# A change to a kernel

A Trainium2 kernel in raw Bass. Each change is traced through the code before it is run; then its result is given, and at the end why.

## The inputs

From the reference program:

~~~python
D_MODEL = 1024
BATCH = 1
SEQ = 256
DEPTH = 2
DEC_BATCH = 8
DEC_SEQ = 1
PAST_LEN = 256
PAGE_SIZE = 128
N_A_LAYERS = DEPTH // 2
N_B_LAYERS = DEPTH - N_A_LAYERS
N_DENSE = (DEPTH + 1) // 2
N_MOE = DEPTH // 2
GLA_HEADS = 4
GLA_KEY_DIM = D_MODEL // 2
GLA_VAL_DIM = D_MODEL
GLA_DK = GLA_KEY_DIM // GLA_HEADS
GLA_DV = GLA_VAL_DIM // GLA_HEADS
GLA_GATE_RANK = 16
GLA_GATE_NORM = 16.0
GLA_CHUNK = 64
GLA_IN_DIM = 2 * GLA_KEY_DIM + 2 * GLA_VAL_DIM + GLA_GATE_RANK
SB_HEADS = 16
SB_HEAD_DIM = D_MODEL // SB_HEADS
SB_QBLOCK = 128
SB_BIAS_INIT = -7.0
D_FF = 2816
N_EXPERTS = 8
TOP_K = 2
D_FF_EXPERT = 3584
EPS = 1e-6
kernel_name = "yoco_gla_stickbreaking_adaln_decoder_step"
~~~

The reference program's inputs, by name, type and shape:

~~~text
x_prompt: float32 [1, 256, 1024]
x_sample: float32 [8, 1, 1024]
cache_k: float32 [20, 128, 16, 64]
cache_v: float32 [20, 128, 16, 64]
state_gla: float32 [1, 8, 4, 128, 256]
page_table: int32 [8, 2]
c_prompt: float32 [1, 1024]
c_sample: float32 [8, 1024]
ada_w: float32 [2, 1024, 6144]
ada_b: float32 [2, 6144]
norm_mix: float32 [2, 1024]
norm_ffn: float32 [2, 1024]
gla_w_in: float32 [1, 1024, 3088]
gla_w_gate2: float32 [1, 16, 512]
gla_b_gate: float32 [1, 512]
gla_norm: float32 [1, 256]
gla_w_out: float32 [1, 1024, 1024]
kv_norm: float32 [1024]
kv_ada_w: float32 [1024, 2048]
kv_ada_b: float32 [2048]
kv_w: float32 [1024, 2048]
sb_w_q: float32 [1, 1024, 1024]
sb_b: float32 [1, 16]
sb_w_out: float32 [1, 1024, 1024]
ffn_w_gate_up: float32 [1, 1024, 5632]
ffn_w_down: float32 [1, 2816, 1024]
moe_w_router: float32 [1, 1024, 8]
moe_b_router: float32 [1, 8]
moe_w_gate_up: float32 [1, 8, 1024, 7168]
moe_w_down: float32 [1, 8, 3584, 1024]
final_norm: float32 [1024]
final_ada_w: float32 [1024, 2048]
final_ada_b: float32 [2048]
~~~

## The kernel

This version passes the check below. Parts that the changes do not touch are left out, as marked.

~~~python
from contextlib import ExitStack
import concourse.bass as bass
from concourse import mybir
ALU = mybir.AluOpType
ACT = mybir.ActivationFunctionType
AX = mybir.AxisListType
F32 = mybir.dt.float32
F32R = mybir.dt.float32r
U32 = mybir.dt.uint32
I32 = mybir.dt.int32
P = 128
D = 1024
KC = D // P
# ... lines 14 to 16 left out
TT = 3
TOK = [P, P, NB]
NC9 = 1 + NB
STRIP = 32
# ... lines 21 to 27 left out
FF, FE, NE = 2816, 3584, 8
# ... lines 29 to 39 left out
CAP = 96
ROUNDS = 3
OUT = D // (ROUNDS + 1)
ROUNDS_AT = (3, 3, 2, 3, 3, 3, 3, 2)
CAP_AT = [STRIP * r for r in ROUNDS_AT]
LIGHT = [p for p in range(len(ROUNDS_AT)) if ROUNDS_AT[p] == 2]
E_RING = 6
TILE = 4096
MIX0, FFN0, MIX1, KV, FFN1, FINAL = range(6)
# ... lines 49 to 52 left out
ROOT_NO = {MIX0: 0, FFN0: 1, MIX1: 2, FFN1: 3, FINAL: 4}
SHIFT = {MIX0: 0, FFN0: 24, KV: 96, MIX1: 48, FFN1: 72, FINAL: 112}
SCALE = {MIX0: 8, FFN0: 32, KV: 104, MIX1: 56, FFN1: 80, FINAL: 120}
GAIN = {MIX0: 0, FFN0: 16, KV: 32, MIX1: 8, FFN1: 24, FINAL: 40}
GATE = {MIX0: 16, FFN0: 40, MIX1: 64, FFN1: 88}
# ... lines 58 to 64 stand in the diff
BESIDE_STATES = {1: 8, 3: 9}
# ... lines 66 to 70 left out
ADA_NEEDED = {m: parts_before(n) for m, n in {MIX0: 4, FFN0: 10, MIX1: 18, KV: 22, FFN1: 26, FINAL: 32}.items()}
# ... lines 72 to 87 left out
LAST_IN = [max(n for n, s in enumerate(SLOT_AT) if s == slot) for slot in OLD_SLOTS]
# ... lines 89 to 91 left out
DOWN_CHUNKS = (4, 4, 4, 4, 3, 3, 3, 3)
# ... lines 93 to 99 stand in the diff
SAMPLES_AT = 18
WORK = 13 * 1024 + 96
WORK3 = WORK - 3 * P - SH
SPLIT = [t for t in STREAM if t[0] not in ("k_cache", "v_cache", "ada")]
UNIT_AT = {t: 4 * n for n, t in enumerate(SPLIT)}
# ... lines 105 to 123 left out
def build(nc, A, O, cap=CAP):
    y_prompt, y_sample, k_prompt, v_prompt, gla_prompt, k_sample, v_sample, gla_sample = O
    ctx = ExitStack()
    with ctx:
# ... lines 128 to 143 left out
        mod = sb("mod", [P, P, NC9])
        gain = sb("gain", [P, 6, KC, NC9])
# ... lines 146 to 154 left out
        ident = sb("ident", [P, P])
        ones = sb("ones", [P, P])
        neg_after = sb("neg_after", [P, P])
        before = sb("before", [P, P])
# ... lines 159 to 167 left out
        psum = ctx.enter_context(nc.psum_tensor("psum", [P, 8 * 512], F32))
        pb = [psum[:, i * 512:(i + 1) * 512] for i in range(8)]
# ... lines 170 to 265 left out
        size_key = st_sb(stage, "size_key", [P, NE])
# ... lines 267 to 273 left out
        is_at = st_sb(stage, "is_at", [P, NE, NE])
        by_pair = st_sb(stage, "by_pair", [P, NE, NE])
# ... lines 276 to 284 left out
        h_tok = st_sb(stage, "h_tok", [P, TT, D])
# ... lines 286 to 288 left out
        token_r = st_sb(stage, "token_r", [P, TT, 2], F32R)
        row_from = st_sb(stage, "row_from", [P, NE], U32)
        x_tok = st_sb(stage, "x_tok", [P, 2, D])
# ... lines 292 to 294 left out
        picks = st_sb(routing, "picks", [P, NE * TT, CAP], F32R)
# ... lines 296 to 298 left out
        xe = st_sb(gathered, "xe", [P, KC, CAP])
# ... lines 300 to 309 left out
        last_kept = y_g[0:KC, 0:3 * P]
# ... lines 311 to 322 left out
        S = {}
# ... lines 324 to 427 left out
        def rows(w, lo, n, c0=0, c1=D):
            return w[lo:lo + n * P, c0:c1].rearrange("(k p) c -> p k c", p=P)
        @block.sync
        def _(eng):
# ... lines 432 to 493 left out
                    eng.dma_start(cols8(dst), rows(w, 0, KC, c, c + 512)).then_inc(landing, 16)
# ... lines 495 to 502 stand in the diff
                eng.dma_start(to, src).then_inc(e_loaded[j], 16)
# ... lines 504 to 513 left out
        def _(eng):
            eng.memset(ones[:], 1.0).then_inc(S["consts"], 1)
            eng.memset(ident[:], 0.0).then_inc(S["consts"], 1)
# ... lines 517 to 537 left out
            for g in range(STRIPS):
                lo = g * STRIP
                eng.tensor_copy(of_sample[lo:lo + STRIP, :], ident[lo:lo + STRIP, lo + STRIP - NB:lo + STRIP]).then_inc(S["consts"], 1)
# ... lines 541 to 573 left out
            eng.tensor_copy(ident_r[:], ident[:]).then_inc(S["att_consts"], 1)
# ... lines 575 to 577 left out
            for g in range(STRIPS):
                lo, at0 = g * STRIP, g % 2 * 2 + g // 2
                eng.wait_ge(S["att_consts"], 4 + 2 * g)
                eng.tensor_copy(own[lo:lo + STRIP, :],
                                ident[lo:lo + STRIP, lo + g % 2 * 8:lo + g % 2 * 8 + 8]).then_inc(S["att_consts"], 1)
# ... lines 583 to 596 left out
            for t, outs in ((0, (k_prompt, v_prompt)), (1, (k_prompt, v_prompt)), (2, (k_sample, v_sample))):
                for s, o in enumerate(outs):
                    flat = o.rearrange("b s h d -> (b s) (h d)")
                    lo = t * P if t < 2 else 0
                    eng.dma_start(flat[lo:lo + TOK[t], :],
                                  kvtok[0:TOK[t], t, s * D:(s + 1) * D]).then_inc(S["kv_stored"], 16)
            def expert_rows(e):
# ... lines 604 to 615 stand in the diff
                    expert_rows(e)
            with eng.Else():
                for t in range(TT):
                    eng.wait_ge(S["y_kept"], 2 * t + 2)
                    dst_y = (y_prompt[0, t * P:(t + 1) * P, :] if t < 2 else y_sample.rearrange("b s d -> (b s) d"))
                    eng.dma_start(dst_y, ytok[0:TOK[t], t, :]).then_inc(S["y_stored"], 16)
# ... lines 622 to 627 left out
        def _(eng):
# ... lines 629 to 643 left out
            def ada_turn(i):
                if i != LAST_OF[i]:
                    return
                part = PART_OF[i]
                eng.wait_ge(S["ada_copied"], part + 1)
                for j in range(4):
                    last = eng.transpose(part_bank(i)[:, j * P:(j + 1) * P], ada_row[:, part % 2, j * P:(j + 1) * P], ident[:])
                last.then_inc(S["ada_turned"], 1)
# ... lines 652 to 661 left out
            def ada_whole(i):
                landed(eng, "ada", i)
                ada_strips(i, 0)
                ada_strips(i, 1)
            def ada_behind(m):
                eng.wait_ge(S["ada_kept"], parts_before(BEHIND_SUMS[m][0]))
# ... lines 668 to 672 left out
            def ada(lo, hi, ends=False):
                for u in range(lo, hi):
                    i, j = u // 4, u % 4
                    if j == 0 and i >= 1 and i in ADA_STARTS:
                        eng.wait_ge(S["ada_kept"], parts_before(i))
                    elif j == 0 and i >= 2 and i == FIRST_OF[i]:
                        eng.wait_ge(S["ada_kept"], parts_before(i - 1))
# ... lines 680 to 691 left out
            eng.transpose(pb[4][:, P:P + VEC_B], h[0:VEC_B, 1, 0:P], ident[0:VEC_B, 0:VEC_B]).then_inc(S["vec_turned"], 1)
# ... lines 693 to 704 left out
            eng.wait_ge(S["ada_kept"], 1)
# ... lines 706 to 714 left out
            eng.wait_ge(S["ada_kept"], 2)
# ... lines 716 to 719 left out
            def free_bank(n):
                if n >= 4:
                    who, value = empt[n - 4]
                    eng.wait_ge(S[who], value)
# ... lines 724 to 727 left out
            def project(kind, n_tiles, m, first=0, then=None):
                for i in range(first, n_tiles):
                    for js in ((0, 1, 2), (3,)) if i == 0 and m in (IN_FFN, IN_Q) else ((0,), (1,), (2,), (3,)):
# ... lines 731 to 733 left out
                        for k in range(KC):
                            if i == 0 and 0 in js:
                                if k == 0 and m in SHORT_IN:
                                    eng.wait_ge(S["hsl_ready"], SHORT_IN.index(m) + 1)
# ... lines 738 to 874 left out
            eng.wait_ge(S["ada_kept"], parts_before(10))
# ... lines 876 to 882 left out
            for i in range(11):
                if i in BESIDE_UP:
                    eng.wait_ge(S["ada_kept"], parts_before(BESIDE_UP[i]))
# ... lines 886 to 916 left out
            eng.wait_ge(S["ada_kept"], parts_before(22))
# ... lines 918 to 920 left out
            def behind_kv(i):
                if i in TURN_AFTER:
                    if TURN_AFTER[i] == 0:
                        eng.wait_ge(S["ada_kept"], parts_before(22))
# ... lines 925 to 1018 left out
            project("sb_out", 2, IN_SB_OUT)
# ... lines 1020 to 1027 stand in the diff
                    eng.wait_ge(S["h_tok_kept"], i - 1)
                for j in range(4):
                    last = eng.transpose(pb[6 + i % 2][0:TOK[t], j * P:(j + 1) * P], h[:, 4 * a + j, t * P:t * P + TOK[t]], ident[:])
                last.then_inc(S["h_tok_turned"], 1)
            eng.wait_ge(S["hs_ready"], FFN1 + 1)
            for k in range(KC):
# ... lines 1034 to 1046 stand in the diff
                n = TOK[t]
                to = pb[5][0:n, t * NE:(t + 1) * NE]
                eng.matmul(to, before[0:n, 0:n], chosen[0:n, t, :], start=True, stop=t == 0)
                for s in range(t):
                    eng.matmul(to, ones[:, 0:n], chosen[:, s, :], start=False, stop=s == t - 1)
            for t in range(TT):
# ... lines 1053 to 1082 stand in the diff
                            last = eng.transpose(pb[bank0 + a][:, k * CAP:k * CAP + n], xe_rows[0:n, (4 * a + k) * P:(4 * a + k + 1) * P],
                                                 ident[0:n, 0:n])
                        last.then_inc(S["xe_turned"], 1)
                def up_rounds(outs, tokens, j, k, width, first, stop, behind=None):
                    pieces = expert_cols(j, k, 0, 4 * width).rearrange("p (c s i) -> p c s i", c=4, s=4)
                    for r in ((0, 2, 1) if behind else range(len(outs))):
                        if behind and r == 1:
                            eng.wait_ge(S["y_e_kept"], behind)
# ... lines 1091 to 1105 left out
                def light_rounds(outs, tokens, j, k, width, first, stop):
# ... lines 1107 to 1109 left out
                            last = eng.matmul(outs[r][s * STRIP:(s + 1) * STRIP, :], tokens[:, s % 2 * STRIP:(s % 2 + 1) * STRIP], w,
                                              start=first and r == 0, stop=stop, skip_group_check=True)
# ... lines 1112 to 1126 stand in the diff
                        for t in range(TT):
                            n = TOK[t]
                            last = eng.matmul(pb[5][0:CAP, e:e + 1], picks[0:n, e * TT + t, :].bitcast(F32), gate_tok[0:n, t, e:e + 1],
                                              start=t == 0, stop=t == TT - 1)
                    last.then_inc(S["weights_found"], 1)
# ... lines 1132 to 1137 stand in the diff
                        last = eng.matmul(pb[TOKEN_BANKS[0][k // 4]][:, k % 4 * P:(k % 4 + 1) * P], ident[0:KC, k:k + 1].to_broadcast([KC, P]),
                                          last_kept[:, n * P:(n + 1) * P], start=True, stop=True)
                    last.then_inc(S["row_spread"], 1)
                def place_tokens(e, p):
                    n = CAP_AT[p]
# ... lines 1143 to 1148 stand in the diff
                            last = eng.matmul(pb[TOKEN_BANKS[t][c]], place[0:n, p % 2, t * P:(t + 1) * P],
                                              y_of[p][0:n, c * 512:(c + 1) * 512], start=p == PLACED_IN[e][0], stop=p == PLACED_IN[e][-1])
# ... lines 1151 to 1159 left out
                def last_samples():
                    n = CAP_AT[-1]
                    eng.wait_ge(S["y_e_kept"], NE + 1)
# ... lines 1163 to 1166 left out
                def last_tokens(t):
                    n = CAP_AT[-1]
                    eng.wait_ge(S["x_final"], 3 + t)
                    eng.wait_ge(S["y_g_kept"], 2)
                    for c in range(2):
# ... lines 1172 to 1181 stand in the diff
                    for j in range(PER_E):
                        if j < UP_TILES:
                            half, s, tile = j // (2 * HALF_TILES), j % (2 * HALF_TILES) // HALF_TILES, j % HALF_TILES
                            if j == 0 and e == LIGHT[0] + 1:
                                eng.wait_ge(S["samples_added"], 1)
                            if tile == 0 and s == 0 and e + half >= 1:
                                eng.wait_ge(S["e_silu"], 2 * e + half)
                            if tile == 0 and s == 1 and e + half >= 1:
# ... lines 1190 to 1195 stand in the diff
                            for n in range(2):
                                k = 2 * tile + n
                                last = up_rounds(outs, xe[:, k, :], j, n, width, k == 0, k == KC - 1,
                                                 behind=e if j == 0 and n == 0 and e == LIGHT[0] + 1 else None)
                        else:
# ... lines 1201 to 1203 left out
                            if i == 0 and e >= 1:
                                eng.wait_ge(S["y_e_kept"], e)
# ... lines 1206 to 1208 left out
                            for k in range(DOWN_CHUNKS[i]):
                                c = sum(DOWN_CHUNKS[:i]) + k
                                if e in LIGHT:
                                    last = light_rounds(down_outs(e), at[:, c, :], j, k, OUT, c == 0, c == FEC - 1)
                                else:
                                    last = rounds(down_outs(e), at[:, c, :], j, k, OUT, c == 0, c == FEC - 1, opens=(0, 2))
                        last.then_inc(S["tile_used"], 1)
# ... lines 1216 to 1225 stand in the diff
                            if j == PLACE_AT[p]:
                                place_tokens(e, p)
                        if e in LIGHT and j == SAMPLES_AT:
# ... lines 1229 to 1235 left out
                for k in range(KC):
# ... lines 1237 to 1243 stand in the diff
                    last = eng.transpose(pb[4][0:NE, t * P:t * P + n], logit[0:n, t, :], ident[0:n, 0:n])
# ... lines 1245 to 1292 left out
        def _(eng):
            steps = [0]
            def link(ins):
                steps[0] += 1
                ins.then_inc(S["act_step"], 1)
                eng.wait_ge(S["act_step"], steps[0])
            def split(m, late=False):
# ... lines 1300 to 1307 left out
                if kind == "gla_out" and i == 0 and m % UNITS in S_UNITS:
                    eng.wait_ge(S[f"s0_moved{S0 + 2 * S_UNITS.index(m % UNITS)}"], 32)
                eng.copy(unit(w_hi, kind, m, ks), quarter(slot(kind, i), kind, m % 4, ks)).then_inc(S["hi_ready"], 1)
# ... lines 1311 to 1317 left out
            eng.copy(c_pad[:, :, 0:NC9], pb[5][:, 0:P].rearrange("p (k c) -> p k c", c=16)[:, :, 0:NC9]).then_inc(S["c_kept"], 1)
            def ada_copy(i):
# ... lines 1320 to 1325 left out
                eng.copy(ada_row[:, part % 2, :], part_bank(i)).then_inc(S["ada_copied"], 1)
# ... lines 1327 to 1343 left out
            def high_part(k):
# ... lines 1345 to 1347 left out
                eng.activation(hh[:, k, 0:TP], x_scaled[:, k, 0:TP], ACT.Identity, bias=mod[:, SHIFT[MIX0] + k, 0:1],
                               scale=gain[:, MIX0, k, 0:1]).then_inc(S["hh_ready"], 1)
# ... lines 1350 to 1355 left out
            eng.copy(hh[:, :, TP:T], h[:, :, TP:T]).then_inc(S["hsh_ready"], 1)
# ... lines 1357 to 1362 left out
            def norm(m, splits=True, during=(), after=None):
# ... lines 1364 to 1376 left out
                if m in SHORT:
                    eng.wait_ge(S["hs_ready"], m + 1)
                    eng.copy(hh[:, :, TP:T], h[:, :, TP:T]).then_inc(S["hsh_ready"], 1)
                    for k in range(KC):
                        eng.wait_ge(S["scaled"], m * KC + k + 1)
                        eng.activation(hh[:, k, 0:TP], h[:, k, 0:TP], ACT.Identity,
                                       bias=mod[:, SHIFT[m] + k, 0:1]).then_inc(S["hh_ready"], 1)
# ... lines 1384 to 1388 left out
                for k in range(KC + 1):
                    if k < KC:
                        eng.wait_ge(S["scaled"], m * KC + k + 1)
                        eng.activation(h[:, k, 0:TP], h[:, k, 0:TP], ACT.Identity, bias=mod[:, SHIFT[m] + k, 0:1],
                                       scale=gain[:, m, k, 0:1]).then_inc(S["h_ready"], 1)
                    if splits and k >= 1:
# ... lines 1395 to 1397 left out
                        eng.copy(hh[:, k - 1, :], h[:, k - 1, :]).then_inc(S["hh_ready"], 1)
# ... lines 1399 to 1423 left out
            def keep_v(t):
# ... lines 1425 to 1427 left out
                eng.copy(ktok[:, t, :], pb[6]).then_inc(S["v_kept"], 1)
            for i in range(24):
# ... lines 1430 to 1443 left out
                if i == 22:
                    eng.wait_ge(S["kvs_turned"], 1)
                    eng.copy(rows_kv, pb[7][:, 0:3 * P]).then_inc(S["kvs_kept"], 1)
# ... lines 1447 to 1466 left out
            for b in range(NB):
                if b in BESIDE_STATES:
                    ada(4 * BESIDE_STATES[b], 4 * BESIDE_STATES[b] + 4)
                if b in (4, 6):
                    t = b // 6
                    eng.wait_ge(S["o_gated"], 2 * t + 2)
                    eng.copy(by_half(hh, t), by_half(h, t)).then_inc(S["o_hi"], 1)
# ... lines 1474 to 1482 left out
            eng.copy(hh[:, :, TP:T], h[:, :, TP:T]).then_inc(S["hh_ready"], KC)
# ... lines 1484 to 1489 left out
            for i in range(FFC + 1):
# ... lines 1491 to 1498 left out
                if i >= 1:
                    eng.wait_ge(S["kept_dve"], empt[BLOCK_AT["ffn_up", 2 * i - 2]][1])
                    eng.copy(act_hi[:, i - 1, :], act32[:, (i - 1) % 2, :]).then_inc(S["act_hi_ready"], 1)
# ... lines 1502 to 1509 left out
            eng.copy(qs_tok[:, 512:D], pb[5][0:NB, :]).then_inc(S["qs_kept"], 1)
            def keep_kv(i):
                t, q = TURNS[i]
                eng.wait_ge(S["kv_turned"], i + 1)
                eng.copy(kvtok[0:TOK[t], t, q * 512:(q + 1) * 512], pb[6 + i % 2][0:TOK[t], :]).then_inc(S["kv_kept"], 1)
            for i in range(16):
                eng.copy(kvq[:, i, :], block("kv", i)).then_inc(S["kept_act"], 1)
# ... lines 1517 to 1534 left out
            for g in range(G + 1):
# ... lines 1536 to 1540 left out
                if g >= 1:
                    eng.wait_ge(S["pv_done"], g)
                    eng.copy(hh[:, g - 1, 0:TP], pb[4][:, 0:TP]).then_inc(S["hh_ready"], 1)
# ... lines 1544 to 1555 left out
            eng.copy(hh[:, :, TP:T], rows_s).then_inc(S["os_hi"], 1)
# ... lines 1557 to 1561 left out
            eng.copy(lg8[:], pb[4][0:NE, 0:T]).then_inc(S["lg_kept"], 1)
            def keep_h_tok(i):
                t, a = i // 2, i % 2
                eng.wait_ge(S["h_tok_turned"], i + 1)
                eng.copy(h_tok[0:TOK[t], t, a * 512:(a + 1) * 512], pb[6 + i % 2][0:TOK[t], :]).then_inc(S["h_tok_kept"], 1)
            def send_rows(t):
                eng.wait_ge(S["h_tok_kept"], 2 * t + 2)
                eng.dma_start(h_rows[t * P:t * P + TOK[t], :], h_tok[0:TOK[t], t, :]).then_inc(S["h_rows_sent"], 16)
# ... lines 1570 to 1574 left out
            eng.preload_act_table_set("natural_log_exp_and_others")
# ... lines 1576 to 1596 stand in the diff
                def one_expert(e):
                    n = ROUNDS_AT[e]
# ... lines 1599 to 1606 stand in the diff
                        eng.activation(silu_e[:, 0:n * width].rearrange("p (r c) -> p r c", r=n),
                                       psum[:, 0:n * 512].rearrange("p (r c) -> p r c", r=n)[:, :, 0:width],
                                       ACT.Silu).then_inc(S["e_silu"], 1)
                def keep_last_columns(y):
                    for r in range(ROUNDS):
                        eng.copy(y[r * STRIP:(r + 1) * STRIP, ROUNDS * OUT:D], psum[CAP:P, 6 * 512 + r * OUT:6 * 512 + (r + 1) * OUT])
                def keep_first_columns(y):
                    eng.copy(y[0:CAP, 0:ROUNDS * OUT], psum[0:CAP, 6 * 512:6 * 512 + ROUNDS * OUT]).then_inc(S["y_e_kept"], 1)
                def keep_pieces(y, bank, odd):
# ... lines 1616 to 1625 stand in the diff
                        keep_pieces(y_of[e], Y_BANKS[e], 0).then_inc(S["y_e_kept"], 1)
# ... lines 1627 to 1633 left out
                keep_pieces(y_e, Y_BANKS[-1], 1).then_inc(S["y_e_kept"], 1)
                eng.wait_ge(S["y_g_kept"], 1)
                keep_pieces(y_e, Y_BANKS[-1], 0).then_inc(S["y_e_kept"], 1)
# ... lines 1637 to 1641 left out
                def put_out(t):
                    eng.wait_ge(S["y_final"], t + 1)
                    eng.dma_start(y_prompt[0, t * P:(t + 1) * P, :], x_tok[:, t, :]).then_inc(S["y_stored"], 16)
# ... lines 1645 to 1653 left out
            with eng.Else():
                eng.wait_ge(S["gateT_done"], 1)
                eng.copy(gateT[:], pb[4][0:NE, 0:T]).then_inc(S["gateT_kept"], 1)
                for e in range(NE):
                    eng.wait_ge(S["gbc_done"], e + 1)
                    eng.copy(gate_bc[:, e, :], pb[6 + e % 2][:, 0:T]).then_inc(S["gbc_kept"], 1)
# ... lines 1660 to 1667 left out
                for i in range(6):
                    t, a = i // 2, i % 2
                    eng.wait_ge(S["y_turned"], i + 1)
                    eng.copy(ytok[0:TOK[t], t, a * 512:(a + 1) * 512], pb[4 + i % 2][0:TOK[t], :]).then_inc(S["y_kept"], 1)
        @block.vector
        def _(eng):
            steps = [0]
            def link(ins):
                steps[0] += 1
                ins.then_inc(S["dve_step"], 1)
                eng.wait_ge(S["dve_step"], steps[0])
            def split(m, late=False):
# ... lines 1680 to 1684 left out
                if kind == "gla_out" and i == 0 and m % UNITS in S_UNITS:
                    eng.wait_ge(S[f"s0_moved{S0 + 2 * S_UNITS.index(m % UNITS) + 1}"], 32)
# ... lines 1687 to 1695 left out
            def ada_add(i):
# ... lines 1697 to 1700 left out
                if len(blocks) > 1:
# ... lines 1702 to 1708 left out
                    last.then_inc(S["ada_kept"], 1)
# ... lines 1710 to 1713 left out
                eng.tensor_tensor(to, to, vec_a[:, 4 * o:4 * o + 4].unsqueeze(2).to_broadcast([P, 4, NC9]),
                                  ALU.add).then_inc(S["ada_kept"], 1)
# ... lines 1716 to 1732 left out
            def gain_half(a):
                ks = slice(4 * a, 4 * a + 4)
                eng.wait_ge(S["ada_kept"], 2 * a + 2)
# ... lines 1736 to 1765 left out
            eng.wait_ge(S["hsh_ready"], SHORT.index(MIX0) + 1)
# ... lines 1767 to 1776 left out
            def norm(m):
                eng.wait_ge(S["ada_kept"], ADA_NEEDED[m])
# ... lines 1779 to 1973 left out
            eng.wait_ge(S["ada_kept"], parts_before(14))
# ... lines 1975 to 1994 left out
            eng.wait_ge(S["hsh_ready"], SHORT.index(KV) + 1)
# ... lines 1996 to 2010 left out
            def page1_scores(b):
                eng.tensor_tensor(page_of(b, 1), page_of(b, 1), q_rows[b % Q_ROWS], ALU.mult).then_inc(S["prod1_ready"], 1)
                eng.wait_ge(S["prod1_ready"], b + 1)
                eng.tensor_reduce(zs[:, 1, b, 0:SH], by_head(page_of(b, 1)), AX.X, ALU.add).then_inc(S["z_s_ready"], 1)
# ... lines 2015 to 2032 left out
            def own_values(i):
# ... lines 2034 to 2036 left out
                eng.tensor_tensor(own_v, pb[5].rearrange("p (h d) -> p h d", h=8),
                                  own.unsqueeze(2).to_broadcast([P, 8, SD]), ALU.mult).then_inc(S["own_ready"], 1)
# ... lines 2039 to 2106 left out
            def pick_rows(lo, hi):
                n = (hi - lo) * TT
                return eng.tensor_tensor(picks[:, lo * TT:hi * TT, :], slot_no[:].unsqueeze(1).to_broadcast([P, n, CAP]),
                                         slot_m[:, lo:hi, :].rearrange("p e t -> p (e t)").unsqueeze(2).to_broadcast([P, n, CAP]),
                                         ALU.is_equal)
            pick_rows(0, 1).then_inc(S["rows_placed"], 1)
            sizes = pb[5][:, TT * NE:(TT + 1) * NE]
            ranked = by_pair[:, 1:NE, 1:NE]
            link(eng.scalar_tensor_tensor(size_key[:], sizes, float(NE), iota[:, 0:NE], ALU.mult, ALU.add))
            link(eng.tensor_tensor(ranked, size_key[:, 1:NE].unsqueeze(1).to_broadcast([P, NE - 1, NE - 1]),
                                   size_key[:, 1:NE].unsqueeze(2).to_broadcast([P, NE - 1, NE - 1]), ALU.is_lt))
            link(eng.tensor_reduce(size_rank[:, 1:NE], ranked, AX.X, ALU.add))
            link(eng.tensor_scalar(load_of[:, 1:NE], size_rank[:, 1:NE], float(len(LIGHT)), float(STRIP), ALU.is_lt, ALU.mult))
# ... lines 2120 to 2129 stand in the diff
            link(eng.tensor_tensor(by_pair[:], is_at[:], each, ALU.mult))
            link(eng.tensor_reduce(expert_at[:], by_pair[:], AX.X, ALU.add))
# ... lines 2132 to 2140 left out
            with eng.If(busiest <= cap):
                branched = steps[0]
                eng.wait_ge(S["ada_kept"], ADA_NEEDED[FINAL])
                eng.scalar_tensor_tensor(gain[:, FINAL, :, :], mod[:, SCALE[FINAL]:SCALE[FINAL] + KC, :], 1.0,
# ... lines 2145 to 2164 stand in the diff
                    eng.tensor_tensor(pieces(y_g[0:n, :], 0), pb[Y_BANKS[-1]][0:n, :].rearrange("p (r c) -> p r c", r=2),
                                      pieces(row_bc[0:n, 0, :], 0), ALU.mult).then_inc(S["y_g_kept"], 1)
# ... lines 2167 to 2175 stand in the diff
                    eng.wait_ge(S["weights_found"], 1)
                    link(eng.tensor_tensor(by_pair[0:CAP, :, :], is_at[0:CAP, :, :],
                                           pb[5][0:CAP, 0:NE].unsqueeze(1).to_broadcast([CAP, NE, NE]), ALU.mult))
                    link(eng.tensor_reduce(weight_at[0:CAP, :], by_pair[0:CAP, :, :], AX.X, ALU.add))
# ... lines 2180 to 2189 left out
                def early(e, t):
# ... lines 2191 to 2194 left out
                    eng.tensor_tensor(x_tok[:, t, :], x_tok[:, t, :], sums, ALU.add).then_inc(S["x_final"], 1)
# ... lines 2196 to 2220 left out
                def add_early(e):
                    early(e, 0)
                    early(e, 1)
                    eng.wait_ge(S["back_turned"], 1 + LIGHT.index(e))
# ... lines 2225 to 2242 left out
                def add_last(t):
                    eng.wait_ge(S["back_turned"], 3 + t)
                    two = lambda v: v.rearrange("p (b c) -> p b c", b=2)
                    eng.tensor_tensor(two(x_tok[:, t, :]), bank_pair(t), two(x_tok[:, t, :]), ALU.add).then_inc(S["x_final"], 1)
# ... lines 2247 to 2260 left out
                eng.tensor_reduce(squares_s[:], tmp8[:].rearrange("p k b -> p b k"), AX.X, ALU.add).then_inc(S["ss_s"], 1)
# ... lines 2262 to 2268 left out
                eng.tensor_tensor(hs, hs, mod[:, SHIFT[FINAL]:SHIFT[FINAL] + KC, 1:NC9], ALU.add).then_inc(S["hs_final"], 1)
            with eng.Else():
# ... lines 2271 to 2281 left out
                with eng.Fori(0, NE) as it:
# ... lines 2283 to 2295 left out
                    for n in range(64):
                        eng.wait_ge(S["down_done"], it * 64 + (n + 1))
                        eng.wait_ge(S["down_kept"], it * 64 + (n + 1))
                        add_to_x(pb[n % 4], n % 8, GATE[FFN1], S["down_part"], it * 64 + (n + 1)).then_inc(S["down_kept"], 1)
# ... lines 2300 to 2321 left out
~~~

## The check

Each version is built for the chip and then run in the instruction-level simulator with its race detector on. The run must end, and the outputs must be finite and agree with the reference within bounds. A version can fail by a data race, a semaphore race, a deadlock, NaN or inf, wrong values, a read of memory that it has not written, or a refusal by the build. The simulator fills memory that was never written with NaN and refuses most reads of bytes that still belong to an earlier tile. The race detector takes semaphore waits and drains, with what follows from them, as order. Queue order serves between TensorE's matmuls and transposes, except in the row-tile case below; on another engine it does not order a compute instruction's write after an earlier compute instruction's read, whatever the distance. It also counts as data races, when nothing orders them, two engines on one PSUM bank and 32-partition quadrant, reads included; two matmuls from different row tiles of one tiling mode into one bank and quadrant; and two Pool instructions in which different Q7 cores both read or both write the same 16 partitions, the cores being counted from each operand's start partition. A wait on an engine's compute instruction covers its earlier compute instructions. Most reads of SBUF or PSUM bytes last written under another tensor's name are refused, padding included.

## Change 1, to the kernel above

~~~diff
--- before.py
+++ after.py
@@ -58,7 +58,7 @@
 GLA_GAIN, GLA_BIAS, VEC_B = 48, 50, 54
 ADA_PARTS = ([(0,), (2,), (1,), (3,), (4,), (5,), (6, 7, 8, 9), (10, 11, 16, 17), (12, 13, 14, 15), (24, 25, 26, 27),
               (18, 19, 20, 21), (22,), (23,), (28, 29, 30, 31)])
-PART_BANKS = (0, 1, 0, 1, 2, 3, 2, 4, 5, 4, 6, 7, 6, 2)
+PART_BANKS = (0, 1, 0, 1, 2, 3, 2, 4, 5, 4, 6, 7, 6, 3)
 PART_OF = [part for part, blocks in enumerate(ADA_PARTS) for _ in blocks]
 FIRST_OF = [PART_OF.index(part) for part in PART_OF]
 LAST_OF = [FIRST_OF[i] + len(ADA_PARTS[PART_OF[i]]) - 1 for i in range(len(PART_OF))]
@@ -93,7 +93,9 @@
 PER_E = UP_TILES + len(DOWN_CHUNKS)
 EARLY_TILE = ("ada", 30)
 ROWS_TURN_AT = 21
+ROWS_AT = 1
 WEIGHTS_AT = 4
+X_AT = (5, 7)
 SPREAD_AT = (6, 8, 10)
 PLACED_IN = {LIGHT[0]: range(LIGHT[0]), LIGHT[1]: range(LIGHT[0], len(ROUNDS_AT) - 1)}
 PLACE_AT = {0: 12, 1: 14, 2: 5, 3: 7, 4: 9, 5: 11, 6: 13}
@@ -495,8 +497,6 @@
             eng.wait_ge(S["kv_stored"], 16 * 6)
             eng.wait_ge(S["unit_used"], NU)
             for j in (0, 1, *range(3, E_RING)):
-                if j == 3:
-                    eng.wait_ge(S["expert_rows"], 16)
                 if j >= E_RING - RING:
                     eng.wait_ge(*read_out(*STREAM[LAST_IN[j - (E_RING - RING)]]))
                 to, src = load(j, 0)
@@ -604,12 +604,10 @@
                 n = CAP_AT[e]
                 eng.indirect_dma_start(xe_rows[0:n, :], None, h_rows,
                                        bass.IndirectOffsetOnAxis(row_from[0:n, e:e + 1], 0)).then_inc(S["expert_rows"], 16)
-            eng.wait_ge(S["h_rows_sent"], 16 * TT)
-            eng.wait_ge(S["rows_placed"], 2)
-            expert_rows(0)
             eng.wait_ge(S["most_ready"], 1)
             busiest = eng.value_load(most[0:1, 0:1], min_val=0, max_val=T)
             with eng.If(busiest <= cap):
+                eng.wait_ge(S["h_rows_sent"], 16 * TT)
                 eng.wait_ge(S["rows_placed"], 5)
                 for e in range(1, NE):
                     eng.wait_ge(S["xe_turned"], 2 * e)
@@ -1020,8 +1018,8 @@
             sum_squares(FFN1)
             eng.wait_ge(S["kept_dve"], empt[-1][1])
             eng.wait_ge(S["ada_kept"], parts_before(28))
-            ada_whole(28)
-            ada_whole(29)
+            for i in (28, 29, 30):
+                ada_whole(i)
             def turn_h(i):
                 t, a = i // 2, i % 2
                 if i >= 2:
@@ -1034,13 +1032,13 @@
                 eng.wait_ge(S["h_ready"], LONG_NO[FFN1] * KC + k + 1)
                 last = eng.matmul(pb[4][0:NE, 0:T], w_router[:, k, :], h[:, k, :], start=k == 0, stop=k == KC - 1)
             last.then_inc(S["logits_done"], 1)
-            ada_turn(28)
-            ada_turn(29)
+            turn_h(0)
+            turn_h(1)
             eng.wait_ge(S["lg_kept"], 1)
             for t in range(TT):
                 last = eng.transpose(pb[5][0:TOK[t], t * NE:(t + 1) * NE], lg8[:, t * P:t * P + TOK[t]], ident[0:NE, 0:NE])
             last.then_inc(S["lg_turned"], 1)
-            for i in range(2 * TT):
+            for i in range(2, 2 * TT):
                 turn_h(i)
             eng.wait_ge(S["gates_ready"], 1)
             for t in range(TT):
@@ -1053,30 +1051,25 @@
                 n = TOK[t]
                 last = eng.matmul(pb[5][:, TT * NE:(TT + 1) * NE], ones[0:n, :], chosen[0:n, t, :], start=t == 0, stop=t == 2)
             last.then_inc(S["count_done"], 1)
-            ada_whole(30)
-            def find(e, bank):
-                for t in range(TT):
-                    last = eng.matmul(bank[0:CAP, 2 * e:2 * e + 2], picks[0:TOK[t], e * TT + t, :], token_r[0:TOK[t], t, :],
-                                      start=t == 0, stop=t == TT - 1)
-                return last
+            ada_whole(31)
             eng.wait_ge(S["rows_placed"], 1)
-            find(0, pb[4]).then_inc(S["rows_found"], 1)
-            ada_whole(31)
-            ada_turn(30)
-            for lo, hi, value in ((1, 4, 3), (4, NE, 4)):
-                eng.wait_ge(S["rows_placed"], value)
-                for e in range(lo, hi):
-                    last = find(e, pb[3])
-            last.then_inc(S["rows_found"], 1)
-            ada_turn(31)
+            eng.wait_ge(S["h_tok_kept"], 2 * TT)
+            for a in range(2):
+                for k in range(4):
+                    for t in range(TT):
+                        n = TOK[t]
+                        last = eng.matmul(pb[6 + a][:, k * CAP:(k + 1) * CAP], h_tok[0:n, t, (4 * a + k) * P:(4 * a + k + 1) * P],
+                                          picks[0:n, t, :].bitcast(F32), start=t == 0, stop=t == TT - 1)
+                last.then_inc(S["xe_turned"], 1)
             eng.wait_ge(S["most_ready"], 1)
             busiest = eng.value_load(most[0:1, 0:1], min_val=0, max_val=T)
             with eng.If(busiest <= cap):
-                eng.wait_ge(S["last_gains"], 1)
-                for n, row in enumerate((mod[:, GATE[FFN1]:GATE[FFN1] + KC, 0], gain[:, FINAL, :, 0],
-                                         mod[:, SHIFT[FINAL]:SHIFT[FINAL] + KC, 0])):
-                    last = eng.transpose(pb[2][0:KC, n * P:(n + 1) * P], row, ident[:])
-                last.then_inc(S["once_turned"], 1)
+                def turn_last():
+                    eng.wait_ge(S["last_gains"], 1)
+                    for n, row in enumerate((mod[:, GATE[FFN1]:GATE[FFN1] + KC, 0], gain[:, FINAL, :, 0],
+                                             mod[:, SHIFT[FINAL]:SHIFT[FINAL] + KC, 0])):
+                        last = eng.transpose(pb[4][0:KC, n * P:(n + 1) * P], row, ident[:])
+                    last.then_inc(S["once_turned"], 1)
                 def turn_rows(bank0, n):
                     for a in range(2):
                         for k in range(4):
@@ -1112,15 +1105,22 @@
                     return last
                 def down_outs(e):
                     return [psum[:, Y_BANKS[e] * 512 + r * OUT:Y_BANKS[e] * 512 + (r + 1) * OUT] for r in range(ROUNDS_AT[e])]
-                def turn_x():
-                    for i in range(4):
-                        t, a = i // 2, i % 2
-                        bank = (0, 1, 4, 5)[i]
-                        if bank == 4:
-                            eng.wait_ge(S["rows_placed"], 2)
+                def turn_x(t):
+                    eng.wait_ge(S["y_e_kept"], LIGHT[0])
+                    eng.wait_ge(S["once_kept"], 1 + 2 * t)
+                    for a in range(2):
                         for j in range(4):
-                            last = eng.transpose(pb[bank][:, j * P:(j + 1) * P], x[:, 4 * a + j, t * P:(t + 1) * P], ident[:])
+                            last = eng.transpose(pb[6 + a][:, j * P:(j + 1) * P], x[:, 4 * a + j, t * P:(t + 1) * P], ident[:])
                         last.then_inc(S["once_turned"], 1)
+                def find_rows():
+                    for lo, hi, value in ((0, 4, 3), (4, NE, 4)):
+                        eng.wait_ge(S["rows_placed"], value)
+                        for e in range(lo, hi):
+                            for t in range(TT):
+                                n = TOK[t]
+                                last = eng.matmul(pb[4][0:CAP, 2 * e:2 * e + 2], picks[0:n, e * TT + t, :], token_r[0:n, t, :],
+                                                  start=t == 0, stop=t == TT - 1)
+                    last.then_inc(S["rows_found"], 2)
                 def find_weights():
                     eng.wait_ge(S["gates_kept"], 1)
                     for e in range(NE):
@@ -1132,6 +1132,7 @@
                 def spread_row(n):
                     if n == 0:
                         eng.wait_ge(S["weights_kept"], 1)
+                        eng.wait_ge(S["once_kept"], 1)
                     else:
                         eng.wait_ge(S["row_kept"], n)
                     for k in range(KC):
@@ -1143,6 +1144,7 @@
                     if p == PLACED_IN[e][0]:
                         eng.wait_ge(S["y_e_kept"], e)
                         eng.wait_ge(S["row_kept"], 3)
+                        eng.wait_ge(S["once_kept"], 5)
                     eng.wait_ge(S["place_ready"], p + 1)
                     for t in range(2):
                         for c in range(2):
@@ -1172,10 +1174,6 @@
                         last = eng.matmul(pb[TOKEN_BANKS[t][c]], place[0:n, (NE - 1) % 2, t * P:(t + 1) * P],
                                           y_g[0:n, c * 512:(c + 1) * 512], start=True, stop=True)
                     last.then_inc(S["back_turned"], 1)
-                turn_x()
-                eng.wait_ge(S["expert_rows"], 16)
-                turn_rows(6, CAP_AT[0])
-                eng.wait_ge(S["once_kept"], 5)
                 for e in range(NE):
                     eng.wait_ge(S["xe_act_kept"], e + 1)
                     eng.wait_ge(S["xe_dve_kept"], e + 1)
@@ -1190,6 +1188,7 @@
                                 eng.wait_ge(S["gate_up_kept"], 2 * e + half)
                             if tile == 0 and s == 1 and e + half == 0:
                                 eng.wait_ge(S["rows_placed"], 6)
+                                eng.wait_ge(S["ada_kept"], ADA_NEEDED[FINAL])
                             expert_landed(eng, e, j)
                             width = HALVES[half][1]
                             outs = [pb[ROUNDS_AT[e] * s + r][:, 0:width] for r in range(ROUNDS_AT[e])]
@@ -1216,10 +1215,16 @@
                         if j == ROWS_TURN_AT and e == LIGHT[0]:
                             eng.wait_ge(S["x_final"], 2)
                         if j == ROWS_TURN_AT and e + 1 < NE:
-                            eng.wait_ge(S["expert_rows"], 16 * (e + 2))
+                            eng.wait_ge(S["expert_rows"], 16 * (e + 1))
                             turn_rows(3, CAP_AT[e + 1])
+                        if e == 0 and j == ROWS_AT:
+                            ada_turn(31)
+                            find_rows()
                         if e == LIGHT[0] and j == WEIGHTS_AT:
+                            turn_last()
                             find_weights()
+                        if e == LIGHT[0] and j in X_AT:
+                            turn_x(X_AT.index(j))
                         if e == LIGHT[0] and j in SPREAD_AT:
                             spread_row(SPREAD_AT.index(j))
                         for p in PLACED_IN.get(e, ()):
@@ -1237,7 +1242,7 @@
                     last = eng.transpose(pb[5 + k // 4][0:NB, k % 4 * P:(k % 4 + 1) * P], h[:, k, TP:T], ident[:])
                 last.then_inc(S["hs_turned"], 1)
             with eng.Else():
-                eng.wait_ge(S["expert_rows"], 16)
+                ada_turn(31)
                 eng.wait_ge(S["down_kept"], 1)
                 for t in range(TT):
                     n = TOK[t]
@@ -1576,21 +1581,19 @@
             ada_copy(30)
             eng.wait_ge(S["gates_exp"], 1)
             eng.activation(e2[:, 0:TT], e2[:, 0:TT], ACT.Exp).then_inc(S["gates_exp_done"], 1)
+            def keep_rows(e, bank=3):
+                n = CAP_AT[e]
+                eng.wait_ge(S["xe_turned"], 2 * e + 1)
+                eng.copy(xe[:, 0:4, 0:n], pb[bank][:, 0:4 * CAP].rearrange("p (k c) -> p k c", k=4)[:, :, 0:n]).then_inc(S["xe_act_kept"], 1)
+            keep_rows(0, 6)
             ada_copy(31)
             eng.preload_act_table_set("silu_and_others")
             eng.wait_ge(S["most_ready"], 1)
             busiest = eng.value_load(most[0:1, 0:1], min_val=0, max_val=T)
             with eng.If(busiest <= cap):
-                def keep_rows(e, bank=3):
-                    n = CAP_AT[e]
-                    eng.wait_ge(S["xe_turned"], 2 * e + 1)
-                    eng.copy(xe[:, 0:4, 0:n], pb[bank][:, 0:4 * CAP].rearrange("p (k c) -> p k c", k=4)[:, :, 0:n]).then_inc(S["xe_act_kept"], 1)
-                eng.wait_ge(S["once_turned"], 1)
-                eng.copy(last_kept, pb[2][0:KC, 0:3 * P]).then_inc(S["once_kept"], 1)
-                for i in range(4):
+                def keep_x(i):
                     eng.wait_ge(S["once_turned"], i + 2)
-                    eng.copy(x_tok[:, i // 2, i % 2 * 512:(i % 2 + 1) * 512], pb[(0, 1, 4, 5)[i]]).then_inc(S["once_kept"], 1)
-                keep_rows(0, 6)
+                    eng.copy(x_tok[:, i // 2, i % 2 * 512:(i % 2 + 1) * 512], pb[6 + i % 2]).then_inc(S["once_kept"], 1)
                 def keep_row(n):
                     eng.wait_ge(S["row_spread"], n + 1)
                     eng.copy(row_bc[:, n, :].rearrange("p (b c) -> p b c", b=2), bank_pair(0)).then_inc(S["row_kept"], 1)
@@ -1599,8 +1602,15 @@
                     for half in range(2):
                         width = HALVES[half][1]
                         if e == LIGHT[0] and half == 1:
-                            for row in range(3):
-                                keep_row(row)
+                            eng.wait_ge(S["once_turned"], 1)
+                            eng.copy(last_kept, pb[4][0:KC, 0:3 * P]).then_inc(S["once_kept"], 1)
+                            keep_x(0)
+                            keep_x(1)
+                            keep_row(0)
+                            keep_x(2)
+                            keep_x(3)
+                            keep_row(1)
+                            keep_row(2)
                         eng.wait_ge(S["tile_used"], e * PER_E + (half * 2 + 1) * HALF_TILES)
                         if half == 1:
                             eng.wait_ge(S["gate_up_kept"], e * 2 + 1)
@@ -1616,10 +1626,11 @@
                     n = 2 * STRIP
                     return eng.copy(y[0:n, :].rearrange("p (r s c) -> p r s c", r=2, s=2)[:, :, odd, :],
                                     pb[bank][odd * n:odd * n + n, :].rearrange("p (r c) -> p r c", r=2))
-                eng.wait_ge(S["h_rows_sent"], 16 * TT)
                 for e in range(NE - 1):
                     one_expert(e)
                     keep_rows(e + 1)
+                    if e == LIGHT[0]:
+                        eng.wait_ge(S["h_rows_sent"], 16 * TT)
                     eng.wait_ge(S["tile_used"], e * PER_E + PER_E)
                     if e in LIGHT:
                         keep_pieces(y_of[e], Y_BANKS[e], 1)
@@ -2120,10 +2131,14 @@
             link(eng.tensor_tensor(load_of[:], load_of[:], sizes, ALU.add))
             link(eng.tensor_reduce(w1[:, 7:8], load_of[:], AX.X, ALU.max))
             eng.tensor_copy(most[:], w1[:, 7:8]).then_inc(S["most_ready"], 1)
-            eng.wait_ge(S["rows_found"], 1)
-            eng.tensor_copy(row_from[0:CAP, 0:1], pb[4][0:CAP, 0:1]).then_inc(S["rows_placed"], 1)
-            pick_rows(1, 4).then_inc(S["rows_placed"], 1)
+            pick_rows(1, 4).then_inc(S["rows_placed"], 2)
             pick_rows(4, NE).then_inc(S["rows_placed"], 1)
+            def keep_rows(e, bank=4):
+                n = CAP_AT[e]
+                eng.wait_ge(S["xe_turned"], 2 * e + 2)
+                eng.tensor_copy(xe[:, 4:KC, 0:n],
+                                pb[bank][:, 0:4 * CAP].rearrange("p (k c) -> p k c", k=4)[:, :, 0:n]).then_inc(S["xe_dve_kept"], 1)
+            keep_rows(0, 7)
             each = iota[:, 0:NE].unsqueeze(1).to_broadcast([P, NE, NE])
             link(eng.tensor_tensor(is_at[:], rank_at[:].unsqueeze(2).to_broadcast([P, NE, NE]),
                                    size_rank[:].unsqueeze(1).to_broadcast([P, NE, NE]), ALU.is_equal))
@@ -2145,20 +2160,14 @@
                                          vec_b[:, GAIN[FINAL]:GAIN[FINAL] + KC].unsqueeze(2).to_broadcast([P, KC, NC9]),
                                          ALU.add, ALU.mult).then_inc(S["last_gains"], 1)
                 eng.wait_ge(S["rows_found"], 2)
-                found = pb[3][0:CAP, 2:2 * NE].rearrange("p (e n) -> p e n", n=2)[:, :, 0]
-                by_place = by_pair[0:CAP, 1:NE, 1:NE]
-                link(eng.tensor_tensor(by_place, is_at[0:CAP, 1:NE, 1:NE], found.unsqueeze(1).to_broadcast([CAP, NE - 1, NE - 1]),
-                                       ALU.mult))
-                link(eng.tensor_reduce(size_key[0:CAP, 1:NE], by_place, AX.X, ALU.add))
-                eng.tensor_copy(row_from[0:CAP, 1:NE], size_key[0:CAP, 1:NE]).then_inc(S["rows_placed"], 2)
+                found = pb[4][0:CAP, 0:2 * NE].rearrange("p (e n) -> p e n", n=2)[:, :, 0]
+                by_place = by_pair[0:CAP, :, :]
+                link(eng.tensor_tensor(by_place, is_at[0:CAP, :, :], found.unsqueeze(1).to_broadcast([CAP, NE, NE]), ALU.mult))
+                link(eng.tensor_reduce(size_key[0:CAP, :], by_place, AX.X, ALU.add))
+                eng.tensor_copy(row_from[0:CAP, :], size_key[0:CAP, :]).then_inc(S["rows_placed"], 2)
                 eng.tensor_tensor(gate_tok[:], hit[:], per_expert(w1[:, 0:TT]), ALU.mult)
                 link(eng.tensor_tensor(by_second[:], hit2[:], per_expert(w2[:, 0:TT]), ALU.mult))
                 eng.tensor_tensor(gate_tok[:], gate_tok[:], by_second[:], ALU.add).then_inc(S["gates_kept"], 1)
-                def keep_rows(e, bank=4):
-                    n = CAP_AT[e]
-                    eng.wait_ge(S["xe_turned"], 2 * e + 2)
-                    eng.tensor_copy(xe[:, 4:KC, 0:n],
-                                    pb[bank][:, 0:4 * CAP].rearrange("p (k c) -> p k c", k=4)[:, :, 0:n]).then_inc(S["xe_dve_kept"], 1)
                 def gate_rows():
                     n = 2 * STRIP
                     pieces = lambda v, odd: v.rearrange("p (r s c) -> p r s c", r=2, s=2)[:, :, odd, :]
@@ -2167,9 +2176,8 @@
                     eng.wait_ge(S["y_e_kept"], NE)
                     eng.tensor_tensor(pieces(y_g[0:n, :], 1), pieces(y_e[0:n, :], 1), pieces(row_bc[0:n, 0, :], 1),
                                       ALU.mult).then_inc(S["y_g_kept"], 1)
-                keep_rows(0, 7)
-                eng.wait_ge(S["h_rows_sent"], 16 * TT)
                 def keep_weights():
+                    eng.wait_ge(S["h_rows_sent"], 16 * TT)
                     link(eng.tensor_copy(row_no[0:CAP, 0, :], row_from[0:CAP, :]))
                     for t in (1, 2):
                         eng.tensor_scalar(row_no[0:CAP, t, :], row_no[0:CAP, 0, :], float(-t * P), None, ALU.add)
~~~

### Trace

1. Hunks in order.
- `PART_BANKS[13]` goes from 2 to 3 (blocks 28 to 31).
- New constants are `ROWS_AT = 1` and `X_AT = (5, 7)`.
- The sync queue loses its `expert_rows` 16 wait at j == 3.
- The Pool queue loses `expert_rows(0)`, and its `h_rows_sent` wait moves inside the If.
- TensorE runs `ada_whole(30)` and `turn_h(0)`, `turn_h(1)` earlier. `find` moves from pb[4]/pb[3] into `find_rows` in pb[4]. Expert 0 is now selected by matmul into pb[6], pb[7].
- `turn_last` goes to pb[4], and `turn_x` goes to pb[6], pb[7] during expert 2.
- New waits on `once_kept` and `ada_kept` appear, and the `expert_rows` count drops by one gather. The Else gets `ada_turn(31)`.
- ScalarE and VectorE run `keep_rows(0, ...)` before the branch. `last_kept` and `keep_x` move into expert 2, and the `h_rows_sent` waits move later.
- VectorE now computes all eight columns of `row_from` at once.

2. Part 13. `PART_OF` counts positions: six singles, five groups of four, two singles, then 28 to 31. `LAST_OF[28]` is therefore 31, so the removed `ada_turn(28)`, `(29)` and `(30)` returned at once. Strips 28 to 30 and then 31 go to pb[3], with nothing else printed in pb[3] between them. Its earlier users include the projections, covered by `kept_dve` at `empt[-1][1]`, and ada parts, covered by `parts_before(28)`. The bank of `sum_squares` is left out.

3. Early `turn_h(0)` and `turn_h(1)`. Is h finished? The router matmuls wait `hs_ready` and each `h_ready`, earlier on the same queue. The parts that pb[6] and pb[7] held, up to 12, are covered by `parts_before(28)`. For i = 2, `h_tok_kept` 1 is awaited; for i = 5, 4. ScalarE's `lg_kept` needs only `logits_done`, so no cycle forms.

4. Expert 0's selection. lhsT is `h_tok[0:n, t, 128 columns]`, rhs is `picks[0:n, t, :].bitcast(F32)` of [n, 96], and out is [128, 96]. Four blocks fill 384 of 512 columns. Both operands are fp32 in SBUF. Each group opens at t = 0 and closes at t = 2 before the next opens, so clearing bits of the bank harms no open group. The waits are `rows_placed` 1 (expert 0's picks) and `h_tok_kept` 6, and the latter also frees both banks. Rows 8 and up of t = 2 are not read. Empty slots give zero columns, which are finite. `xe_turned` reaches 2, as before.

5. `rows_placed`. VectorE gives 1, then +2 = 3, +1 = 4, and +2 = 6 after `row_from`. `find_rows` waits 3 for experts 0 to 3, then 4. Pool waits 5, which only the last step meets. TensorE waits 6. `rows_found` gets 2 in one step and the one wait is for 2. All these counts meet.

6. Gathers. Pool issues e = 1 after `xe_turned` 2, giving `expert_rows` 16. TensorE at e = 0, j = 21 waits 16*(0+1) = 16. At e = 3 it waits 64 for gathers 1 to 4; at e = 6, 112 for seven. Each gather waits for the previous turn, so the counts do not mix. `h_rows_sent` 48 precedes the first.

7. Is there a cycle around the late `ada_turn(31)`? TensorE reaches e = 0, j = 1 after `most_ready`, `xe_act_kept` 1 and `xe_dve_kept` 1. VectorE issues `most` and `keep_rows(0, 7)` before `is_at`. ScalarE issues `keep_rows(0, 6)` and then `ada_copy(31)`. None of these needs the late `ada_turn(31)`. VectorE's later add can wait for the turn, and the tensor Else turns it as well. The first expert tiles need no new increment on the printed sync lines.

8. Banks in expert 0. Gate rounds use pb[0] to pb[2]. At j = 1 pb[3] takes the turned ada and pb[4] the found rows. The up rounds into pb[3] to pb[5] begin with s == 1, behind `rows_placed` 6, which follows the pb[4] reader, and `ada_kept` at FINAL, which follows the pb[3] reader. pb[5]'s sizes were read before `most_ready`. Down outputs in pb[6], pb[7] follow both xe copies. A collision on these banks is closed off.

9. `row_from`. `by_place` is now 8 by 8 from `is_at[0:CAP]` and pb[4] columns 0, 2, ..., 14, all written by `find_rows`. Is expert 0's column valid in `is_at`? `expert_at` already reduces all of `is_at`; the setting of `size_rank[:, 0]` is left out. `by_pair` had its last reader linked, `size_key`'s earlier reads are linked, and the new product and reduce are linked in turn.

10. Expert 2, two rounds: gate and up use pb[0] to pb[3]. After j = 4, `turn_last` writes pb[4]. Expert 1's up results there are covered by `gate_up_kept` 4, and expert 2's turned rows by `xe_dve_kept` 3. `find_weights` uses pb[5]. After j = 5, `turn_x(0)` waits `y_e_kept` 2 and `once_kept` 1. After j = 6, `spread_row(0)` waits `weights_kept` and `once_kept` 1. After j = 7, `turn_x(1)` waits `once_kept` 3. Rows 1 and 2 follow `row_kept` 1 and 2. ScalarE's order is last, x0, x1, row 0, x2, x3, rows 1 and 2, which matches. At j = 8 `e_silu` 5 was issued before those copies. `keep_x(i)` waits 2 to 5, and TensorE makes exactly five increments.

11. `TOKEN_BANKS` is left out. Does the row spread share pb[6], pb[7] with x? The x_final wait before `turn_rows(3, ...)` and the weights wait before the row spread fit pb[4], pb[5] for pair 0. Placement at j = 12 waits `once_kept` 5 and so clears all x copies. It also precedes the adds into `x_tok`.

12. Storage lifetimes. `h_tok` is read by the h_rows DMAs while xe is now written. Formerly xe(0) followed `h_rows_sent` through the gather. The old explicit waits stood after `keep_rows(0)`, but that proves no layout. `h_tok` and `x_tok` come from stage, xe from gathered; offsets are left out. ScalarE's silu of expert 0 likewise runs without `h_rows_sent`. Its later y writes follow `keep_rows(1)`, whose rows come from a gather behind 48. VectorE's wait stands before `row_no`. x is read until expert 2, so nothing written in experts 0 and 1 may lie over it; those offsets are also unseen. No printed line shows an overlap.

13. The removed sync wait. Slots from `E_RING - RING` on still wait `read_out`; whether slot 3 is among them depends on RING, left out. The wait could be pacing; no printed buffer is tied to it. The Else no longer waits for h_rows, which matters only if that branch runs.

14. Weighing. Counts, banks and operands agree throughout. What remains is a possible race from unseen overlays of `h_tok` or x. The riskiest new access is the late reuse of pb[3] and pb[4] in expert 0, closed by `eng.wait_ge(S["ada_kept"], ADA_NEEDED[FINAL])` beside `rows_placed` 6. The forecast is a pass, with a data race as the main alternative.

Verdict before the run: it passes the check (chance of passing: 69 in 100).

### Result

The version passed the check.

## Why change 1 passed

A near version failed with a data race:

~~~text
PsumBankConflict: PSUM bank conflict (core 0): DVE READ(psum) and the earlier PE WRITE(psum) both use PSUM bank 2, partitions 0-31, and nothing orders them: the earlier instruction is PE instruction #4088 and engine DVE is only synchronized with PE instructions through #4079.
Prior Instruction I-6514 :  PE Matmult out=[dt.float32@psum_set+1024:[[4096, 32], [1, 512]]] in=[dt.float32@e_ring0_set:[[4096, 128], [512, 4], [1, 128]], dt.float32@xe_set+64:[[768, 128], [1, 32]]] start_tensor_calc=True stop_tensor_calc=False tile_size=(128, 32) tile_position=(0, 0) 
[cut]
~~~

From that version to this one (the hunks that bear on the fault; 4 others are left out):

~~~diff
--- before.py
+++ after.py
@@ -59,5 +59,5 @@
 ADA_PARTS = ([(0,), (2,), (1,), (3,), (4,), (5,), (6, 7, 8, 9), (10, 11, 16, 17), (12, 13, 14, 15), (24, 25, 26, 27),
               (18, 19, 20, 21), (22,), (23,), (28, 29, 30, 31)])
-PART_BANKS = (0, 1, 0, 1, 2, 3, 2, 4, 5, 4, 6, 7, 6, 2)
+PART_BANKS = (0, 1, 0, 1, 2, 3, 2, 4, 5, 4, 6, 7, 6, 3)
 PART_OF = [part for part, blocks in enumerate(ADA_PARTS) for _ in blocks]
 FIRST_OF = [PART_OF.index(part) for part in PART_OF]
@@ -94,4 +94,5 @@
 EARLY_TILE = ("ada", 30)
 ROWS_TURN_AT = 21
+ROWS_AT = 1
 WEIGHTS_AT = 4
 X_AT = (5, 7)
@@ -1066,12 +1062,4 @@
                                           picks[0:n, t, :].bitcast(F32), start=t == 0, stop=t == TT - 1)
                 last.then_inc(S["xe_turned"], 1)
-            ada_whole(31)
-            ada_turn(30)
-            for lo, hi, value in ((0, 4, 3), (4, NE, 4)):
-                eng.wait_ge(S["rows_placed"], value)
-                for e in range(lo, hi):
-                    last = find(e, pb[3])
-            last.then_inc(S["rows_found"], 2)
-            ada_turn(31)
             eng.wait_ge(S["most_ready"], 1)
             busiest = eng.value_load(most[0:1, 0:1], min_val=0, max_val=T)
@@ -1125,4 +1113,13 @@
                             last = eng.transpose(pb[6 + a][:, j * P:(j + 1) * P], x[:, 4 * a + j, t * P:(t + 1) * P], ident[:])
                         last.then_inc(S["once_turned"], 1)
+                def find_rows():
+                    for lo, hi, value in ((0, 4, 3), (4, NE, 4)):
+                        eng.wait_ge(S["rows_placed"], value)
+                        for e in range(lo, hi):
+                            for t in range(TT):
+                                n = TOK[t]
+                                last = eng.matmul(pb[4][0:CAP, 2 * e:2 * e + 2], picks[0:n, e * TT + t, :], token_r[0:n, t, :],
+                                                  start=t == 0, stop=t == TT - 1)
+                    last.then_inc(S["rows_found"], 2)
                 def find_weights():
                     eng.wait_ge(S["gates_kept"], 1)
@@ -1192,4 +1189,5 @@
                             if tile == 0 and s == 1 and e + half == 0:
                                 eng.wait_ge(S["rows_placed"], 6)
+                                eng.wait_ge(S["ada_kept"], ADA_NEEDED[FINAL])
                             expert_landed(eng, e, j)
                             width = HALVES[half][1]
@@ -1220,4 +1218,7 @@
                             eng.wait_ge(S["expert_rows"], 16 * (e + 1))
                             turn_rows(3, CAP_AT[e + 1])
+                        if e == 0 and j == ROWS_AT:
+                            ada_turn(31)
+                            find_rows()
                         if e == LIGHT[0] and j == WEIGHTS_AT:
                             turn_last()
@@ -2159,5 +2161,5 @@
                                          ALU.add, ALU.mult).then_inc(S["last_gains"], 1)
                 eng.wait_ge(S["rows_found"], 2)
-                found = pb[3][0:CAP, 0:2 * NE].rearrange("p (e n) -> p e n", n=2)[:, :, 0]
+                found = pb[4][0:CAP, 0:2 * NE].rearrange("p (e n) -> p e n", n=2)[:, :, 0]
                 by_place = by_pair[0:CAP, :, :]
                 link(eng.tensor_tensor(by_place, is_at[0:CAP, :, :], found.unsqueeze(1).to_broadcast([CAP, NE, NE]), ALU.mult))
~~~

The easiest place to break was the PSUM bank of the last ada part, blocks 28 to 31. VectorE reads it late, while expert 0's matmuls may already be running.

The near version had `PART_BANKS[13]` at 2. Its message pairs a DVE read of bank 2 with a PE matmul writing `psum_set+1024`. The operands `e_ring0_set` and `xe_set+64`, with start True and stop False, fit expert 0's first gate tile, round 2. The message does not name the DVE instruction; it is likely the add of the turned ada part.

The kernel before the change also used bank 2. There `turn_last`'s transposes waited `last_gains`, which VectorE gives after `ADA_NEEDED[FINAL]`, and all of that preceded expert 0. The near version moved these transposes into expert 2, so nothing held the gate matmuls back.

This version puts the part in bank 3. Expert 0's gate rounds use only banks 0 to 2. After the turned ada part itself, bank 3 is next written by the up rounds at j = 4, behind `eng.wait_ge(S["ada_kept"], ADA_NEEDED[FINAL])`. The found rows moved to bank 4, whose reader precedes `rows_placed` 6, awaited at the same place.

The deciding rule is the check's, confirmed by the message: two engines on one bank and quadrant need an order. The PSUM page of the Trainium skill says the same of the chip.

The trace in hindsight. The forecast was right. Step 8 decided it: gate rounds in pb[0] to pb[2], the turned ada in pb[3], and both waits before the up rounds. Step 14 named the same access and its closing line. Step 2 on earlier bank users, step 7 on where VectorE adds the part, step 9 on `size_rank[:, 0]`, step 11 on `TOKEN_BANKS`, step 12 on storage offsets and step 13 on RING rested on left-out lines. The pass settles these for the simulator's run: no race over `h_tok` or x appeared, and the dropped `expert_rows` wait on the sync queue was not needed. The Else branch is settled only if the inputs took it, which the result does not show.

To carry over. When transposes or copies are moved later on the TensorE queue, check whether their waits also kept the following matmuls out of a PSUM bank that VectorE still reads. If so, find the wait that now stands before that bank's first new write.
